# A change to a kernel

A Trainium2 kernel in Tile. Each change is traced through the code before it is run; then its result is given, and at the end why.

## The inputs

From the reference program:

~~~python
D_MODEL = 1024
BATCH = 1
SEQ = 1024
DEPTH = 1
HEAD_DIM = 64
N_HEADS_NA = 8
N_HEADS_DIL = 8
N_HEADS = N_HEADS_NA + N_HEADS_DIL
D_NA = N_HEADS_NA * HEAD_DIM
D_DIL = N_HEADS_DIL * HEAD_DIM
D_MIX = D_NA + D_DIL
D_FF = 2816
GRID_W = 64
NA_KH = 8
NA_KW = 16
NA_COL_BLOCK = 16
NA_COL_SPAN = 32
DIL_PATTERNS = ((128, 1), (512, 4), (2048, 16))
DIL_QBLOCK = 128
T5_BUCKETS = 32
T5_MAX_DIST = 1024
NORM_EPS = 1e-6
MASK_VALUE = -1e30
kernel_name = 'hybrid_na_dilated_macaron_layer'
_drawn_inputs = setup_inputs
def setup_inputs(seed: int = 0) -> dict:
    key = jax.random.key(seed)
    ks = jax.random.split(key, 20)
    def nrm(k, shape, scale):
        return jax.random.normal(k, shape, jnp.float32) * scale
    def gain(k, shape):
        return 1.0 + 0.05 * jax.random.normal(k, shape, jnp.float32)
    return {
        'x': nrm(ks[0], (BATCH, SEQ, D_MODEL), 1.0),
        'ffn1_pre_g': gain(ks[1], (DEPTH, D_MODEL)),
        'ffn1_w_gate': nrm(ks[2], (DEPTH, D_MODEL, D_FF), D_MODEL ** -0.5),
        'ffn1_w_up': nrm(ks[3], (DEPTH, D_MODEL, D_FF), D_MODEL ** -0.5),
        'ffn1_w_down': nrm(ks[4], (DEPTH, D_FF, D_MODEL), D_FF ** -0.5),
        'ffn1_post_g': gain(ks[5], (DEPTH, D_MODEL)),
        'mix_pre_g': gain(ks[6], (DEPTH, D_MODEL)),
        'w_qkv': nrm(ks[7], (DEPTH, D_MODEL, 3 * D_MIX), D_MODEL ** -0.5),
        'na_rel_bias': nrm(ks[8], (DEPTH, N_HEADS_NA, 2 * NA_KH - 1, 2 * NA_KW - 1), 0.5),
        't5_rel_bias': nrm(ks[9], (N_HEADS_DIL, T5_BUCKETS), 0.5),
        'na_out_g': gain(ks[10], (DEPTH, D_NA)),
        'dil_out_g': gain(ks[11], (DEPTH, D_DIL)),
        'w_out': nrm(ks[12], (DEPTH, D_MIX, D_MODEL), D_MIX ** -0.5),
        'mix_post_g': gain(ks[13], (DEPTH, D_MODEL)),
        'ffn2_pre_g': gain(ks[14], (DEPTH, D_MODEL)),
        'ffn2_w_gate': nrm(ks[15], (DEPTH, D_MODEL, D_FF), D_MODEL ** -0.5),
        'ffn2_w_up': nrm(ks[16], (DEPTH, D_MODEL, D_FF), D_MODEL ** -0.5),
        'ffn2_w_down': nrm(ks[17], (DEPTH, D_FF, D_MODEL), D_FF ** -0.5),
        'ffn2_post_g': gain(ks[18], (DEPTH, D_MODEL)),
    }
def setup_inputs(seed=0):
    import zlib
    import numpy as np
    out = dict(_drawn_inputs(seed))
    spreads = {}
    factors = {'ffn2_post_g': 3.675}
    for name, (base, spread) in spreads.items():
        noise = np.random.default_rng([zlib.crc32(name.encode()), seed]).standard_normal(out[name].shape)
        drawn = base * np.exp(spread * noise) if base else spread * noise
        out[name] = jnp.asarray(drawn.astype(out[name].dtype))
    for name, factor in factors.items():
        out[name] = (out[name] * factor).astype(out[name].dtype)
    return out
~~~

## The kernel

This version passes the check below. Parts that the changes do not touch are left out, as marked.

~~~python
from collections import deque
from contextlib import ExitStack
import numpy as np
import concourse.bass as bass
import concourse.tile as tile
from concourse import mybir
from concourse.masks import make_identity
F32 = mybir.dt.float32
F32R = mybir.dt.float32r
I32 = mybir.dt.int32
AF = mybir.ActivationFunctionType
ALU = mybir.AluOpType
PSUM = bass.MemoryType.PSUM
SP, POOL, DVE, ACT = [getattr(mybir.EngineType, e) for e in ("SP", "Pool", "DVE", "Activation")]
SEQ, D, DFF = 1024, 1024, 2816
P, T = 128, 512
KD = D // P
NF, NPAIR = DFF // P, DFF // P // 2
EPS = 1e-6
NEG = -1e30
NP = 4
VW = 130
RW = 132
# ... lines 24 to 26 left out
PASSES = ((A11, B11), (A12, B21), (S2, T2), (S1, T1), (S4, B22), (S3, T3), (A22, T4))
# ... lines 28 to 31 left out
        self.todo = deque()
        self.units, self.fillers = deque(), deque()
        self.left, self.rate, self.debt = 0, 0, 0
        self.steps, self.sums, self.pace = deque(), deque(), 1
# ... lines 36 to 62 left out
    def fill(self, n):
        for _ in range(min(n, len(self.fillers))):
            self.fillers.popleft()()
    def behind(self, f, *engines):
        with ExitStack() as st:
            for e in engines:
                st.enter_context(self.tc.issue_after(next(
                    i for i in reversed(self.nc.cur_bb.bb.instructions) if i.engine == e)))
            f()
class Weights:
    def __init__(self, c, srcs):
        self.c, self.srcs, self.raw, self.ready = c, deque(srcs), deque(), deque()
    def fetch(self):
        if self.srcs:
            raw = self.c.wp.tile([P, 1024], F32, tag="raw", name="wraw", bufs=2)
            self.c.nc.sync.dma_start(raw, self.srcs.popleft())
            self.raw.append(raw)
    def prepare(self):
        c, nc = self.c, self.c.nc
        raw = self.raw.popleft()
        hi, lo = [c.wp.tile([P, 1024], F32R, tag=t, name="w" + t, bufs=4) for t in ("hi", "lo")]
# ... lines 84 to 87 left out
    def next(self, ready=2):
# ... lines 89 to 93 left out
def rstd_turns(c, ss, n, more=None):
    nc, k = c.nc, ss.shape[1]
    h, y, e = [c.small.tile([P, 4], F32, tag=t, name=t)[:, :k] for t in ("v", "y", "e")]
    def begin():
        if more is not None:
            nc.vector.scalar_tensor_tensor(h, ss, 0.5 / n, more, op0=ALU.mult, op1=ALU.add)
        else:
            x = ss
            if len(ss.shape) == 3:
                nc.vector.tensor_add(h, ss[:, :, 0], ss[:, :, 1])
                x = h
            nc.vector.tensor_scalar(h, x, 0.5 / n, 0.5 * EPS, op0=ALU.mult, op1=ALU.add)
        nc.vector.tensor_scalar(y.bitcast(I32), h.bitcast(I32), 1, None, op0=ALU.logical_shift_right)
        nc.vector.tensor_scalar(y.bitcast(I32), y.bitcast(I32), -1.0, float(0x5F3759DF - 2**22 - 2**31),
                                op0=ALU.mult, op1=ALU.add)
# ... lines 109 to 116 left out
def rstd_of(c, ss, n, more=None):
    y, turns = rstd_turns(c, ss, n, more)
# ... lines 119 to 125 left out
def transpose_in(c, x, hi, lo, tag="tr", pool=None):
    nc = c.nc
    ps = (pool or c.pst).tile([P, 4, P], F32, tag=tag, name="trp")
# ... lines 129 to 132 left out
class Operand:
    def __init__(self, c, gain, which):
        self.c, self.gain, self.x, self.parts, self.wait, self.open = c, gain, {}, {}, deque(), 0
# ... lines 136 to 138 left out
    def second(self):
        for b in (S1, S2, S3, S4, A22):
            self.x[b] = [self.c.xb.tile([P, 4, T], F32R, tag=f"x{b}{i}", name=f"x{b}{i}") for i in range(2)]
# ... lines 142 to 144 left out
    def squares(self, ts, xs, junk=None):
        c = self.c
        ss = c.small.tile([P, 4], F32, tag="ss", name="ss")
        xns = [None if junk is not None else c.xp.tile([P, D], F32, tag="xn", name="xn", bufs=c.xn) for _ in ts]
        for i, (x, xn) in enumerate(zip(xs, xns)):
            sumsq(c, x, ss[:, i:i + 1], xn if junk is None else junk)
        return ts, xs, xns, ss
    def scale(self, ts, xs, xns, ss):
        r = rstd_of(self.c, ss[:, :len(ts)], D)
        for i, n in enumerate(zip(ts, xs, xns)):
            self.c.sums.append(lambda i=i, n=n: self.tile(*n, r[:, i:i + 1]))
    def tile(self, t, x, xn, r):
        c, nc = self.c, self.c.nc
        if xn is None:
            xn = c.xp.tile([P, D], F32, tag="xn", name="xn", bufs=c.xn)
        nc.vector.scalar_tensor_tensor(xn, x, r, self.gain, op0=ALU.mult, op1=ALU.mult)
        a1, a2 = xn[:, :T], xn[:, T:]
        if t < 4:
            nc.gpsimd.dma_start(self.saved[t], xn)
            self.parts[t] = deque(((A11, a1), (A12, a2)))
        else:
            self.wait.append((t, a1, a2))
            self.sums()
    def sums(self):
# ... lines 169 to 172 left out
        t, a1, a2 = self.wait.popleft()
        x1 = c.xp.tile([P, D], F32, tag="x1", name="x1", bufs=c.deep)
# ... lines 175 to 178 left out
        add, sub = nc.vector.tensor_add, nc.vector.tensor_sub
# ... lines 180 to 183 left out
    def put(self, t):
        for i in range(5 if t >= 4 else 2):
            self.c.steps.append(lambda: self.one(t))
    def one(self, t):
        while not self.parts.get(t):
            self.c.sums.popleft()()
        b, src = self.parts[t].popleft()
        cols = slice(t % 4 * P, t % 4 * P + P)
# ... lines 192 to 204 left out
def nat_mm(c, acc, x, t, k, ws, start, stop):
    sl, cols = slice(t * P, (t + 1) * P), slice(k % 2 * T, k % 2 * T + T)
    hi, lo = ws[k // 2]
# ... lines 208 to 215 left out
def nat_weights(c, ready=2):
    return [c.w.next(ready) for _ in range(2)]
def nat_fillers(c, x, part, halves):
    for g in halves:
        ws = []
        for t in range(4):
            acc = []
            for k in range(4):
                def filler(g=g, t=t, k=k, ws=ws, acc=acc):
                    ws.extend(() if ws else nat_weights(c, 1))
                    acc.extend(() if acc else [nat_bank(c)])
# ... lines 227 to 229 left out
                c.fillers.append(filler)
    return ws
class RightSums:
    def __init__(self, c, pairs):
        self.c, self.pairs, self.r = c, pairs, {}
    def load(self, i):
        c = self.c
        if i < len(self.pairs):
            r = self.r[i] = c.tj.tile([P, 4, T], F32, tag="r", name="tr")
            l, u = self.pairs[i][0]
            c.nc.sync.dma_start(r[:, 0:4:3, :], l)
            c.nc.sync.dma_start(r[:, 1:3, :], u)
    def steps(self):
        return [lambda: self.load(0)] + [lambda i=i: self.c.behind(lambda: self.sums(i), DVE)
                                                for i in range(len(self.pairs))]
    def sums(self, i):
        nc, r = self.c.nc, self.r.pop(i)
        nc.vector.tensor_sub(r[:, 0:2], r[:, 1:3], r[:, 0:2])
        nc.vector.tensor_sub(r[:, 2], r[:, 2], r[:, 0])
        nc.vector.tensor_sub(r[:, 3], r[:, 3], r[:, 2])
        nc.gpsimd.dma_start(self.pairs[i][1].rearrange("j p x -> p j x"), r)
        self.load(i + 1)
# ... lines 252 to 258 stand in the diff
            r = self.raw[b] = c.wg.tile([P, 4, T], F32, tag="r", name="wraw")
# ... lines 260 to 268 stand in the diff
    def mm(self, ps, w, i, a, go_on=False, cols=slice(0, T)):
        hi, lo = w
        xhi, xlo = self.op.x[a]
        for k in range(4):
            sl = slice(k * P, (k + 1) * P)
            mm3(self.c, ps[:, cols], hi[:, i, sl], lo[:, i, sl], xhi[:, k, cols], xlo[:, k, cols],
                not go_on and k == 0, k == 3, go_on)
            if k % 2:
                self.c.step()
    def bank(self):
        return self.c.psm.tile([P, T], F32, tag="mm", name="mmp")
    def keep(self, ps, tag):
        s = self.c.sp.tile([P, T], F32, tag=tag, name=tag)
        self.c.nc.scalar.copy(s, ps)
        return s
# ... lines 284 to 294 stand in the diff
        self.fetch_left(1)
    def ahead(self, begun=(), ready=None):
        c, nc = self.c, self.c.nc
        late = None
        self.begun = dict(enumerate(begun))
        if 0 not in self.w:
            self.split_left(0)
        for b in range(self.early):
# ... lines 303 to 315 stand in the diff
                s1 = None if b >= len(begun) else a
                if s1 is not None:
                    a = self.bank()
                self.mm(a, w, 1, A12, s1 is None)
                self.sink.first(b, a, True, *(() if s1 is None else (s1,)))
            c.tick()
        if ready:
            c.behind(self.begin, DVE, ACT)
        late()
    def save(self, b, a):
        self.kept[b], s1 = self.c.dr.tile([P, T], F32, name="s1d"), self.keep(a, "s1")
        self.c.nc.gpsimd.dma_start(self.kept[b], s1)
        return s1
    def prepare(self, b):
# ... lines 330 to 332 left out
        r, w = self.raw.pop(b), self.w.setdefault(b, {})
        t2 = self.c.wt.tile([P, 1, T], F32, tag="t", name="traw")
        def direct():
            if b >= self.early:
                w["g"] = self.split(r[:, 0:4:3, :], "g")
# ... lines 338 to 340 left out
        def second():
            w[T2] = self.split(t2, "t", self.c.wt)
        def sums():
            w[T1] = self.split(r[:, 0:2, :], "m")
        def rest():
            w[B22] = self.split(r[:, 2:4, :], "n")
            self.fetch(b + 2)
        return direct, second, sums, rest
    def begin(self):
        direct, second, *self.more = self.prepare(0)
        direct()
        second()
# ... lines 353 to 355 left out
    def run(self, final=None):
        c, nc, sp = self.c, self.c.nc, self.c.sp
        last = None
        for b in range(self.n):
            w, early = self.w.pop(b), b < self.early
            direct, second, sums, rest = self.prepare(b + 1)
# ... lines 362 to 408 left out
class GatePairs:
# ... lines 410 to 413 left out
    def first(self, b, ps, keep, s1=None):
# ... lines 415 to 424 left out
    def tile(self):
        return self.c.cp.tile([P, T], F32, tag="g1", name="sg", bufs=3)
    def second(self, b, ps, u2):
        c, nc = self.c, self.c.nc
        sg = self.sg.pop(b)
        if u2 is None:
            g = sg
            nc.vector.tensor_mul(g, ps, sg)
        else:
            t = c.cp.tile([P, T], F32, tag="t", name="sgt", bufs=1)
            nc.sync.dma_start(t, sg)
            g = self.tile()
            nc.vector.tensor_add(g, ps, u2)
            nc.vector.tensor_mul(g, g, t)
        nc.gpsimd.dma_start(self.g[A12 if b % 2 else A11][b // 2], g)
        self.got[b, 0] = g
    def last(self, b, gate, up):
# ... lines 442 to 448 left out
        a11, a12, a21, a22 = [self.got.pop(k) for k in ((b - 1, 0), (b, 0), (b - 1, 1), (b, 1))]
# ... lines 450 to 456 left out
            nc.gpsimd.dma_start(self.g[k][i], v)
class Passes:
    def __init__(self, c, n, left, right, take, last=None):
        self.c, self.left, self.right, self.take = c, left, right, take
        self.own = not isinstance(left, Operand)
        groups = [list(range(i, min(i + 4, n))) for i in range(0, n, 4)]
        self.groups = [groups] * 6 + [last or groups]
# ... lines 464 to 483 stand in the diff
            nc.vector.tensor_sub(w[side][:, 1, :m], raw[:, :m], w[side][:, 0, :m].bitcast(F32))
        for j, i in enumerate(ids):
            lhs = [w[0][:, h, j, :] for h in range(2)] if self.own else [h[:, i, :] for h in self.left.x[a]]
            self.ready.append((lhs, [w[-1][:, h, j, :] for h in range(2)]))
    def run(self, *which, upto=6):
        c = self.c
        for p in which:
            chained = PASSES[p][0] in CHAINED
# ... lines 492 to 494 left out
            for gi, g in enumerate(groups):
                while self.todo and self.todo[0][0] <= upto and len(self.ready) < len(g) + 3:
                    self.fetch()
                ops = [self.ready.popleft() for _ in g]
                end = gi == len(groups) - 1
                for t in range(4):
# ... lines 501 to 503 left out
                    for j, ((ahi, alo), (bhi, blo)) in enumerate(ops):
# ... lines 505 to 513 left out
def combine(c, halves, rows, wide=False):
    nc = c.nc
    w = 4 * VW if wide else T
    first = c.ha.tile([P, 4, 2, w], F32, tag="ha", name="ha")
    second = c.second = c.hb.tile([P, 4, 2, w], F32, tag="hb", name="hb")
# ... lines 519 to 551 left out
class Finish:
    def __init__(self, c, src, dst, gain, op):
        self.c, self.src, self.dst, self.gain, self.op = c, src, dst, gain, op
# ... lines 555 to 558 left out
    def load(self):
        c = self.c
        self.xt = [c.xp.tile([P, D], F32, tag="xl", name="xl", bufs=4) for _ in range(4)]
        for t in range(4):
            c.nc.sync.dma_start(self.xt[t], self.src[4 + t])
        self.q = c.small.tile([P, 4], F32, tag="q", name="q", bufs=1)
    def end(self, t, h):
# ... lines 566 to 569 left out
        for g, queue in enumerate((nc.sync, nc.scalar)):
            sl = slice(g * T, g * T + T)
            nc.vector.scalar_tensor_tensor(x[:, sl], h[:, sl], r, x[:, sl], op0=ALU.mult, op1=ALU.add)
            queue.dma_start(self.dst[t][:, sl], x[:, sl])
    def scale(self, t0, n):
        r = rstd_of(self.c, self.ss[:, t0:t0 + n], D)
        self.r = {**getattr(self, "r", {}), **{t0 + i: r[:, i:i + 1] for i in range(n)}}
    def rest(self, ts, h):
        c, nc = self.c, self.c.nc
        xs = [c.xp.tile([P, D], F32, tag="x", name="x") for t in ts]
        for t, x in zip(ts, xs):
            nc.gpsimd.dma_start(x, self.src[t])
        def add(t, x):
            nc.vector.scalar_tensor_tensor(x, h(t), self.r[t], x, op0=ALU.mult, op1=ALU.add)
            nc.gpsimd.dma_start(self.dst[t], x)
        c.sums.extend([lambda: None] * 2 + [lambda t=t, x=x: add(t, x) for t, x in zip(ts, xs)])
        if self.op is not None:
            c.sums.append(lambda: self.op.norm(ts, xs))
def bias_consts():
    d = np.arange(-255, 256)
    def bucket(rel):
        n = np.abs(rel)
        large = 8 + (np.log(np.maximum(n, 1) / 8.0) / np.log(128.0) * 8).astype(np.int64)
        large = np.minimum(large, 15)
        return np.where(rel > 0, 16, 0) + np.where(n < 8, n, large)
    onehot = np.zeros((32, 1022), np.float32)
    onehot[bucket(d), np.arange(511)] = 1.0
    onehot[bucket(4 * d), 511 + np.arange(511)] = 1.0
    lncount = np.empty((1, 1022), np.float32)
    lncount[0, :511] = np.where(np.abs(d) <= 64, 0.0, NEG)
    cnt = (np.abs(d) <= 64).astype(np.int64) + (d % 4 == 0)
    lncount[0, 511:] = np.where(cnt > 0, np.log(np.maximum(cnt, 1)), NEG)
    c = np.arange(P) % 8
    e = np.arange(8)
    m = np.zeros((P, 16, 3, 8), np.float32)
# ... lines 605 to 638 stand in the diff
    def first(self, b, ps, keep):
        self.put(b, 0, 0, ps)
    def second(self, b, ps, u2):
        c = self.c
        k = c.cp.tile([P, T], F32, tag="g1", name="k")
        c.nc.vector.tensor_add(k, ps, u2)
        self.put(b, 1, 0, k)
    def last(self, b, q, k):
        self.put(b, 0, 1, q)
        self.put(b, 1, 1, k)
    def put(self, b, kind, h, x):
        c, nc = self.c, self.c.nc
        p = QK_ORDER[b]
        e = c.sp.tile([P, 2, T], F32R, tag="qk", name="qk", bufs=c.qkbufs)
        strip = kind == 0 and p < NP
        parts = [e[:, 0], e[:, 1]]
        if kind and p >= NP:
            x = x.rearrange("p (t c) -> p c t", c=4)
            parts = [e[:, j].rearrange("p (c t) -> p c t", c=4) for j in range(2)]
        if kind == 0:
            sc = e[:, 1].bitcast(F32)
            if strip:
                nc.scalar.activation(sc.rearrange("p (s r c) -> p r s c", r=8, s=8),
                                     x.rearrange("p (r s c) -> p r s c", r=8, s=8), AF.Copy, scale=0.125)
            else:
                nc.scalar.activation(sc, x, AF.Copy, scale=0.125)
            x = sc
        nc.scalar.copy(parts[0], x)
        nc.vector.tensor_sub(parts[1], x, parts[0].bitcast(F32))
        d = c.qk[p][kind]
        if not strip and not (kind and p >= NP):
            nc.gpsimd.dma_start(d[:, :, h * T:(h + 1) * T], e.bitcast(F32))
            return
        for j in range(2):
            if strip:
                dst = d[:, j].rearrange("p (s r c) -> p s (r c)", s=8, r=16)[:, :, h * 64:h * 64 + 64]
                nc.gpsimd.dma_start(dst, e[:, j].bitcast(F32).rearrange("p (s x) -> p s x", s=8))
            else:
                dst = d[:, j].rearrange("p (c h t) -> p h c t", c=4, h=2)[:, h]
                nc.gpsimd.dma_start(dst, parts[j].bitcast(F32))
# ... lines 679 to 701 left out
        for _, _, _, neg, ex, out in self.rows:
# ... lines 703 to 712 left out
def dil_values(c, pool, p, n):
# ... lines 714 to 716 left out
    v, at = c.v[1], c.v[1].offset + (p - NP) * VW
# ... lines 718 to 730 left out
class DilPair:
# ... lines 732 to 752 left out
    def unit(self, hd, st, q, g, part, quad, un, po):
# ... lines 754 to 756 left out
        first = quad * 4 + un * 2
        def scores():
# ... lines 759 to 762 left out
            for j in range(2):
# ... lines 764 to 771 left out
                else:
# ... lines 773 to 775 left out
                    x0 = k0 - blk * P + 128
# ... lines 777 to 782 left out
                neg = self.ob[:, blk, VW + hd:VW + hd + 1] if part else self.sa[:, blk, hd:hd + 1]
                u.rows.append((out, bias, sj, neg, ex, pj))
        def outs():
            if un == 0:
                po.append(c.pso.tile([P, 4, 65], F32, tag="o", name="po"))
# ... lines 788 to 811 left out
    def merge(self):
# ... lines 813 to 816 left out
        na, nb = sa, obn[:, :, VW:RW]
# ... lines 818 to 826 left out
        def sums():
# ... lines 828 to 847 left out
def put_values(c, g, t, x):
    for i in range(2):
        if g:
            dst = c.v[1].rearrange("(m c i) f -> m i c f", c=4, i=16)[2 * t + i]
        else:
            dst = c.v[0].rearrange("(s r c) f -> r s c f", s=8, r=16)[2 * t + i]
        c.nc.gpsimd.dma_start(dst, x[i * 64:i * 64 + 64])
def na_bias(c, p, hd):
    nb = c.gp.tile([P, 2, 384], F32, tag="g", name="nb")
# ... lines 857 to 866 left out
def na_unit(c, p, hd, s, og, vs, st, nb, stt, po, done):
# ... lines 868 to 871 left out
    def scores():
        ps = c.pss.tile([P, 512], F32, tag="s", name="sp")
        pv = ps[:, :n * P].rearrange("p (r e) -> p r e", r=16)
# ... lines 875 to 884 left out
    def outs():
        if i4 == 0:
            po.append(c.pso.tile([P, 4, 65], F32, tag="o", name="po"))
# ... lines 888 to 901 left out
class GroupNorm:
    def __init__(self, c, og, b0, gain, strip, ot):
        self.c, self.og, self.b0, self.gain, self.strip, self.ot = c, og, b0, gain, strip, ot
    def squares(self, cols, part=0):
# ... lines 906 to 914 left out
        self.r, turns = rstd_turns(self.c, self.ss if parts == 2 else self.ss[:, :, 0], 512)
        return turns
    def scale(self):
        def one(i):
            o = self.og[:, self.b0 + i, :]
            self.c.nc.vector.scalar_tensor_tensor(o, o, self.r[:, i:i + 1], self.gain, op0=ALU.mult, op1=ALU.mult)
        return [lambda i=i: one(i) for i in range(4)]
    def put(self, i):
        c, nc, b, ot = self.c, self.c.nc, self.b0 + i, self.ot
        o = self.og[:, b, :]
        if not self.strip:
            hi, lo = [ot[b // 4][:, j, :, b % 4 * P:b % 4 * P + P] for j in range(2)]
            transpose_in(c, o, hi, lo)
            return
        ps = c.pst.tile([P, 4, P], F32, tag="tr", name="trp")
        for j in range(4):
            nc.tensor.transpose(ps[:, j, :], o[:, j * P:(j + 1) * P], c.ident)
        for hf in range(2):
            src = ps[:, :, hf * 64:hf * 64 + 64].rearrange("p k (r c) -> p k r c", r=8)
            hi, lo = [ot[hf][:, j].rearrange("p k (r s c) -> p k r s c", r=8, s=8)[:, :, :, b, :] for j in range(2)]
            nc.scalar.copy(hi, src)
            nc.vector.tensor_sub(lo, src, hi.bitcast(F32))
def layer(tc, a, out):
    nc = tc.nc
    c = Ctx(tc)
    with ExitStack() as ctx:
        def pool(name, bufs, stack=ctx, **kw):
            return stack.enter_context(tc.tile_pool(name=name, bufs=bufs, reuse_waits="tile", **kw))
        def sub():
            return ctx.enter_context(ExitStack())
# ... lines 945 to 947 left out
        def ordered(*more):
            return tc.manual_schedule(engines={mybir.EngineType.PE, *more})
        c.dr = pool("dr", 1, space=bass.MemoryType.DRAM)
# ... lines 951 to 954 left out
        c.gab = [c.dr.tile([8, P, 640], F32, name=f"gab{i}") for i in range(2)]
        c.nb = c.dr.tile([8, P, 16, 24], F32, name="nb")
        c.qk = [[c.dr.tile([P, 2, SEQ], F32, name=f"qk{p}_{k}") for k in range(2)] for p in range(8)]
        c.v = [c.dr.tile([SEQ, 4 * VW], F32, name=f"v{g}") for g in range(2)]
        c.ob = [c.dr.tile([SEQ, RW], F32, name=f"ob{g}") for g in range(4)]
        x1 = [c.dr.tile([P, D], F32, name=f"x1_{t}") for t in range(8)]
        x2 = [c.dr.tile([P, D], F32, name=f"x2_{t}") for t in range(8)]
        x0 = [a["x"][t * P:(t + 1) * P, :] for t in range(8)]
        o = [out[t * P:(t + 1) * P, :] for t in range(8)]
        ts1, tsv, ts2 = [[c.dr.tile([4, P, T], F32, name=f"ts{w}_{i}") for i in range(n)]
                         for w, n in (("1", NPAIR), ("v", 4), ("2", NPAIR))]
        def right(w, ts, where):
            def get(i):
                q = {k: ts[i][j] for j, k in enumerate((T1, T3, T2, T4))}
                for (g, u), k in zip(((0, 0), (0, 1), (1, 1)), (B11, B21, B22)):
                    ch = where(i)[u]
                    q[k] = w[g, ch // 2][:, ch % 2 * T:ch % 2 * T + T]
                return q
            return get
        get1, get2 = [right(w, ts, lambda i: (2 * i, 2 * i + 1)) for w, ts in ((a["wd1"], ts1), (a["wd2"], ts2))]
        getv = right(a["wv"], tsv, lambda i: (i, i + 4))
        def down_sums(w, ts):
            return RightSums(c, [([w[g, i].rearrange("p (j x) -> p j x", j=2) for g in range(2)], ts[i])
                                 for i in range(NPAIR)]).steps()
        def value_sums(w, ts):
            return RightSums(c, [([w[g, i // 2:i // 2 + 3:2, :, i % 2 * T:i % 2 * T + T].rearrange("j p x -> p j x")
                                   for g in range(2)], ts[i]) for i in range(4)]).steps()
        def plan(n, at):
            c.flush()
# ... lines 984 to 991 stand in the diff
        def prep_pool(stack, gains, xn=2, deep=1):
            c.deep = deep
# ... lines 994 to 1006 stand in the diff
            e = sub()
            early_pools(e)
            if begin:
                left_pool(e)
                pg.start()
            begun = begin(pg) if begin else ()
            plan(pg.early, turns)
            r = sub()
            def ready(prep=prep):
                c.flush()
                prep.close()
                c.wg, c.tj, c.wt = [pool(n, b, r, side="right") for n, b in (("wg", 2), ("tj", 1), ("wt", 1))]
                pg.fetch(0)
                pg.fetch(1)
            pg.ahead(begun, ready)
# ... lines 1022 to 1031 stand in the diff
                                 [[0, 1], [2, 3], [4, 5, 6, 7, 8, 9, 10]] if pre is None else None))
                q = pool("praw", 4, r, side="right")
                w0 = c.hb.tile([P, 2, 2, 2, T], F32R, tag="hb", name="pw0")
                w1 = [c.xa.tile([P, 4, T], F32R, tag=f"x{A11}{i}", name="pw1").rearrange("p (h m) x -> p h m x", h=2)
                      for i in range(2)]
                for w2 in ([w0[:, i] for i in range(2)], w1):
                    ps[0].fetch(w2, [q.tile([P, 2, T], F32, tag="x", name="praw") for _ in range(2)])
                r.close()
            pg.run(final)
            w.close()
            prep, ps = prep2, ps[0]
            c.xp = pool("post", 1, w)
            m = sub()
            c.pw, c.pr, c.ha, c.tj = pool("pw", 5, w), pool("pr", 4, w), pool("ha", 1, w), pool("tj", 1, m)
            fin = Finish(c, src, dst, load_gain(c, post, "post"), None)
            hs = {}
            def rows(t, h):
                hs[t] = h.rearrange("p a b -> p (a b)")
                if pre is None and t >= 4:
                    fin.end(t, hs[t])
            ps.take = combine(c, fin.half, rows)
            spread(more, 36)
            c.todo[7] = lambda f=c.todo[7]: (f(), c.behind(
                lambda: nc.scalar.activation(fin.gain, fin.gain, AF.Copy, scale=0.5), ACT))
            ps.run(0, 1, 2, 3, 4)
            c.flush()
            m.close()
            if pre is None:
                prep_pool(prep, [])
                plan(24, {0: [lambda: fin.scale(0, 4), lambda: fin.rest([0, 1], hs.get)],
                          6: [lambda: fin.rest([2, 3], hs.get)], 12: [fin.load]})
            else:
                gain, = prep_pool(prep, [(pre, "pre")])
# ... lines 1065 to 1071 stand in the diff
            return op, fin, hs, prep
        heads = [(p, hd) for p in QK_ORDER for hd in range(2)]
        pairs, loaded = {}, deque()
        def load_head():
            if not heads:
                return
            p, hd = heads.pop(0)
            third = p >= NP and (2 * (p - NP) + hd) % 3 == 2
            st = load_stack(c, p, hd, c.op if third else c.stk)
# ... lines 1081 to 1083 left out
            loaded.append((pairs[p], st, g))
        def next_head():
            if len(loaded) < 2 + (len(heads) > 9):
                load_head()
            return loaded.popleft()
        def queued(f):
            c.behind(f, SP, POOL)
        s1, s2, xas = sub(), sub(), sub()
        gemm_psum(s1)
        c.xa = pool("xa", 1, xas, side="right")
        prep = sub()
        with ExitStack() as order:
            order.enter_context(ordered(DVE, ACT))
            c.deep, c.xn = 2, 3
            c.xp = pool("xp", 2, prep, side="right")
            def load(ts, queues):
                for t, q in zip(ts, queues):
                    xs[t] = c.xp.tile([P, D], F32, tag="x", name="x", bufs=4)
                    q.dma_start(xs[t], x0[t])
            xs = {}
            load((0, 1), (nc.sync, nc.scalar))
            op0 = Operand(c, load_gain(c, a["ffn1_pre_g"], "pre"), 0)
            def begin(pg):
                load((2, 3), (nc.scalar, nc.sync))
                def drain():
                    while c.sums:
                        c.sums.popleft()()
                def norm(*ts):
                    op0.scale(*n[ts])
# ... lines 1113 to 1117 left out
                pg.split_left(0)
# ... lines 1119 to 1121 left out
                pg.split_left(1)
                acc, s1 = [pg.bank() for _ in range(2)], []
                for b in range(2):
                    pg.mm(acc[b], pg.w[b], 0, A11, cols=slice(0, 256))
# ... lines 1126 to 1129 left out
                for b in range(2):
                    pg.mm(acc[b], pg.w[b], 0, A11, cols=slice(256, 512))
                    s1.append(pg.save(b, acc[b]))
                    if b:
                        op0.one(1)
                load((4, 5), (nc.gpsimd, nc.gpsimd))
                op0.one(2)
                op0.one(3)
                order.close()
                order.enter_context(ordered())
# ... lines 1140 to 1171 stand in the diff
            c.flush()
            e.close()
            prep.close()
# ... lines 1175 to 1181 stand in the diff
            vp.take = combine(c, lambda t, g, h: None, vrows, True)
            nc.sync.dma_start(c.second[:, :, 0], vs1.rearrange("t p x -> p t x"))
# ... lines 1184 to 1190 stand in the diff
            vp.run(6)
            e.close()
            c.sp, c.cp, c.qkbufs = pool("sp", 2, w), pool("cp", 2, w), 3
            for n in ("stk", "gp"):
                setattr(c, n, pool(n, 2, s2, side="right"))
            c.vp = pool("vp", 1, s2, side="right")
            def first_bias():
                by_residue(nc.gpsimd.tensor_copy, loaded[0][2][:, 0], loaded[0][2][:, 2])
            plan(8, {5: [lambda: queued(load_head)], 7: [lambda: queued(load_head), lambda: queued(first_bias)]})
            pg.run()
            w.close()
            qkv.close()
            s1.close()
        dil, na = [[[a["wo"][g, i] for i in ii] for g in range(2)] for ii in ((0, 1), (2, 3))]
        c.w = Weights(c, dil[1] + dil[0] + na[1] + na[0] + dil[1] + na[1])
        s7, s3, s4, s5 = sub(), sub(), sub(), sub()
        ogp = pool("og", 1, s3, side="right")
        og = c.og = [ogp.tile([P, 8, 512], F32, name=f"og{g}") for g in range(2)]
        for n, b in (("at", 2), ("pp", 4), ("ptp", 3)):
            setattr(c, n, pool(n, b, s4, side="right"))
        for n, b, st in (("pst", 2, s7), ("pss", 2, s5), ("pso", 2, s5), ("psm", 2, s5)):
            setattr(c, n, pool(n, b, st, space=PSUM))
        gd = c.at.tile([P, D], F32, tag="gd", name="gd", bufs=1)
        nc.sync.dma_start(gd[:, 0:512], a["na_out_g"].broadcast_to([P, 512]))
        nc.sync.dma_start(gd[:, 512:D], a["dil_out_g"].broadcast_to([P, 512]))
        c.cmask = c.at.tile([P, 384], F32, tag="cmask", name="cmask", bufs=1)
# ... lines 1217 to 1220 left out
        def attended():
            ops.close()
# ... lines 1223 to 1228 left out
            def begin():
                xo["ws"] = nat_fillers(c, ot[0], xo["part"], (1, 0))
                c.rate = (len(c.fillers) - 3) / c.left
# ... lines 1232 to 1239 left out
        early = [GroupNorm(c, og[0], 4 * quad, gd[:, :512], True, None) for quad in range(2)]
# ... lines 1241 to 1249 left out
        with ordered(DVE, ACT):
# ... lines 1251 to 1270 left out
            for p in range(NP):
                for hd in range(2):
                    vs, st, nb = next_head()
# ... lines 1274 to 1286 left out
            turns, scales = early[1].root(), early[1].scale()
            for i, put in enumerate(puts):
                first = turns[2 * i:2 * i + 2] if i < 2 else scales[i - 2:i - 1]
# ... lines 1290 to 1302 left out
        with ordered():
# ... lines 1304 to 1307 left out
            prep = sub()
# ... lines 1309 to 1312 left out
            pg = gate_pairs(3, op, a["wg2"], a["wu2"], 10)
            fin = Finish(c, x1, x2, p2, op)
            hs = [part, hs1p.tile([P, 4, D], F32, name="hs")]
            A = lambda *ts: lambda: fin.rest(ts, lambda t: hs[t // 4][:, t % 4, :])
            U = lambda t: lambda: op.put(t)
            def sink(h, t, g, ps):
                cols = slice(g * T, (g + 1) * T)
# ... lines 1320 to 1387 left out
~~~

## The check

Each version is built for the chip and then run in the instruction-level simulator with its race detector on. The run must end, and the outputs must be finite and agree with the reference within bounds. A version can fail by a data race, a semaphore race, a deadlock, NaN or inf, wrong values, a read of memory that it has not written, or a refusal by the build. The simulator fills memory that was never written with NaN and refuses most reads of bytes that still belong to an earlier tile. Tile gives a tile its slot at its first write; tiles of one tag take their slots in the order in which the code first writes them, while other ready work may be reordered; a deadlock over slots is found when the kernel is built.

## Change 1, to the kernel above

~~~diff
--- before.py
+++ after.py
@@ -252,7 +252,7 @@
 class PairGemm:
     def __init__(self, c, op, srcs, early, sink):
         self.c, self.op, self.srcs, self.early, self.sink = c, op, srcs, early, sink
-        self.n, self.raw, self.w, self.kept = len(srcs), {}, {}, {}
+        self.n, self.raw, self.w, self.kept, self.place, self.raws = len(srcs), {}, {}, {}, None, None
     def fetch(self, b):
         c, nc = self.c, self.c.nc
         if b < self.n:
@@ -260,9 +260,10 @@
             left, up = [s.rearrange("p (i x) -> p i x", i=2) for s in self.srcs[b]]
             nc.sync.dma_start(r[:, 0:4:3, :], left)
             nc.sync.dma_start(r[:, 1:3, :], up)
-    def split(self, raw, tag, pool=None):
+    def split(self, raw, tag, pool=None, place=None):
         c, nc = self.c, self.c.nc
-        hi, lo = [(pool or c.wr).tile(list(raw.shape), F32R, tag=tag + p, name="w" + p) for p in ("hi", "lo")]
+        hi, lo = place() if place else [(pool or c.wr).tile(list(raw.shape), F32R, tag=tag + p, name="w" + p)
+                                        for p in ("hi", "lo")]
         nc.scalar.copy(hi, raw)
         nc.vector.tensor_sub(lo, raw, hi.bitcast(F32))
         return hi, lo
@@ -284,11 +285,11 @@
     def fetch_left(self, b):
         if b < min(self.early, self.n):
             c = self.c
-            self.raw[b] = c.wg.tile([P, 2, T], F32, tag="g", name="graw")
+            self.raw[b] = (self.raws or c.wg).tile([P, 2, T], F32, tag="raw" if self.raws else "g", name="graw")
             c.nc.sync.dma_start(self.raw[b], self.srcs[b][0].rearrange("p (i x) -> p i x", i=2))
     def split_left(self, b):
         if b < self.early:
-            self.w[b] = self.split(self.raw.pop(b), "g")
+            self.w[b] = self.split(self.raw.pop(b), "g", None, None if b % 3 else self.place)
             self.fetch_left(b + 2)
     def start(self):
         self.fetch_left(0)
@@ -303,13 +304,16 @@
             if ready and b == self.early - 1:
                 ready()
             w = self.w.pop(b)
-            if b + 1 not in self.w:
+            later = self.place and b == 1
+            if b + 1 not in self.w and not later:
                 self.split_left(b + 1)
             a = self.begun.pop(b, None)
             if a is None:
                 a = self.bank()
                 self.mm(a, w, 0, A11)
                 self.save(b, a)
+            if later:
+                c.behind(lambda: self.split_left(b + 1), ACT, DVE)
             if late:
                 late()
             def late(b=b, a=a, w=w):
@@ -464,20 +468,32 @@
         if self.own:
             self.groups[0] = [groups[0][:2], groups[0][2:]] + groups[1:]
         self.todo = deque((p, g[j:j + 2]) for p in range(7) for g in self.groups[p] for j in range(0, len(g), 2))
-        self.ready = deque()
+        self.ready, self.places, self.loaded, self.raws = deque(), deque(), deque(), None
+    def load(self, raw):
+        p, ids = self.todo[len(self.loaded)]
+        for j, i in enumerate(ids):
+            self.c.nc.sync.dma_start(raw[:, j], self.right(i)[PASSES[p][1]])
+        self.loaded.append(raw)
     def fetch(self, w=None, raws=()):
         c, nc = self.c, self.c.nc
-        p, ids = self.todo.popleft()
+        p, ids = self.todo[0]
         a, b = PASSES[p]
         m, raws = len(ids), deque(raws)
+        if self.places:
+            w = [self.places.popleft()()]
+            if not self.loaded:
+                self.load(self.raws.tile([P, 2, T], F32, tag="raw", name="praw"))
+        self.todo.popleft()
         if w is None:
             w = c.pr.tile([P, 1 + self.own, 2, 2, T], F32R, tag="w", name="pw")
             w = [w[:, side] for side in range(1 + self.own)]
         for side in range(1 + self.own):
-            raw = raws.popleft() if raws else c.pw.tile([P, 2, T], F32, tag="raw", name="praw")
+            loaded = bool(self.loaded)
+            raw = (self.loaded or raws).popleft() if self.loaded or raws else c.pw.tile([P, 2, T], F32, tag="raw",
+                                                                                       name="praw")
             if side < self.own:
                 nc.sync.dma_start(raw[:, :m], self.left[a][ids[0]:ids[0] + m].rearrange("i p x -> p i x"))
-            else:
+            elif not loaded:
                 for j, i in enumerate(ids):
                     nc.sync.dma_start(raw[:, j], self.right(i)[b])
             nc.scalar.copy(w[side][:, 0, :m], raw[:, :m])
@@ -605,34 +621,52 @@
     m[:, :, 0] = np.where(e[None] >= c[:, None], 0.0, NEG)[:, None]
     m[:, :, 2] = np.where(e[None] < c[:, None], 0.0, NEG)[:, None]
     return onehot, lncount, m.reshape(P, 384)
-def build_bias(c, rel, t5, onehot, lncount):
-    nc = c.nc
+def bias_steps(c, rel, t5, onehot, lncount, bp):
+    nc, g = c.nc, c.nc.gpsimd
     stk = c.dr.tile([8, 8, 15, 24], F32, name="stk")
     tab = c.dr.tile([2, 8, T], F32, name="tab")
-    t5t = c.bp.tile([32, 8], F32, tag="b0", name="t5t")
-    nc.gpsimd.dma_start(t5t, t5.rearrange("h b -> b h"))
-    for i in range(2):
-        oh = c.bp.tile([P, T], F32, tag="oh", name="oh")
+    kept = {}
+    def load(i):
+        kept["oh"], kept["lc"] = [c.bp.tile([P, T], F32, tag=t, name=t) for t in ("oh", "lc")]
         cols = slice(511 * i, 511 * i + 511)
-        nc.gpsimd.dma_start(oh[:32, :511], onehot[:, cols])
-        lc = c.bp.tile([P, T], F32, tag="lc", name="lc")
-        nc.gpsimd.dma_start(lc[:8, :511], lncount[:, cols].broadcast_to([8, 511]))
+        g.dma_start(kept["oh"][:32, :511], onehot[:, cols])
+        g.dma_start(kept["lc"][:8, :511], lncount[:, cols].broadcast_to([8, 511]))
+    def begin():
+        c.bp = bp()
+        kept["t5"] = c.bp.tile([32, 8], F32, tag="t5", name="t5t")
+        g.dma_start(kept["t5"], t5.rearrange("h b -> b h"))
+        kept["neg"] = c.bp.tile([P, 384], F32, tag="neg", name="neg")
+        g.memset(kept["neg"], NEG)
+        load(0)
+    def table(i):
+        oh, lc = kept["oh"], kept["lc"]
         ps = c.pst.tile([P, 4, P], F32, tag="tr", name="tabp").rearrange("p a b -> p (a b)")
-        nc.tensor.matmul(ps[:8, :511], t5t, oh[:32, :511], start=True, stop=True)
+        nc.tensor.matmul(ps[:8, :511], kept["t5"], oh[:32, :511], start=True, stop=True)
         nc.vector.tensor_add(lc[:8, :511], ps[:8, :511], lc[:8, :511])
-        nc.gpsimd.dma_start(tab[i, :, :511], lc[:8, :511])
-        g = c.gab[i]
-        dst = bass.AP(tensor=g.tensor, offset=g.offset, ap=[[P * 640, 8], [641, P], [1, 511]])
-        nc.gpsimd.dma_start(dst, tab[i, :, :511].unsqueeze(1).broadcast_to([8, P, 511]))
-    neg = c.bp.tile([P, T], F32, tag="oh", name="neg")
-    nc.gpsimd.memset(neg[:, :384], NEG)
-    nc.gpsimd.dma_start(c.nb.rearrange("h p r e -> p h (r e)"), neg[:, :384].unsqueeze(1).broadcast_to([P, 8, 384]))
-    for cc in range(8):
-        nc.gpsimd.dma_start(stk[cc], rel[:, :, 7 - cc:31 - cc])
-    for r in range(16):
+        g.dma_start(tab[i, :, :511], lc[:8, :511])
+        if i == 0:
+            load(1)
+    def shift(h):
+        for i in range(2):
+            x = c.gab[i]
+            dst = bass.AP(tensor=x.tensor, offset=x.offset + h * P * 640, ap=[[641, P], [1, 511]])
+            g.dma_start(dst, tab[i, h:h + 1, :511].broadcast_to([P, 511]))
+    def fill(h):
+        g.dma_start(c.nb[h:h + 2].rearrange("h p r e -> p h (r e)"),
+                    kept["neg"].unsqueeze(1).broadcast_to([P, 2, 384]))
+    def shifted(cc):
+        g.dma_start(stk[cc], rel[:, :, 7 - cc:31 - cc])
+    def rows(r):
         r0 = min(max(r - 4, 0), 8)
-        nc.gpsimd.dma_start(c.nb[:, r * 8:r * 8 + 8, r0:r0 + 8, :].rearrange("h c r e -> c h (r e)"),
-                            stk[:, :, r0 - r + 7:r0 - r + 15, :].rearrange("c h r e -> c h (r e)"))
+        g.dma_start(c.nb[:, r * 8:r * 8 + 8, r0:r0 + 8, :].rearrange("h c r e -> c h (r e)"),
+                    stk[:, :, r0 - r + 7:r0 - r + 15, :].rearrange("c h r e -> c h (r e)"))
+    at = {0: [begin], 1: [lambda: table(0)], 2: [lambda: table(1)]}
+    for n in range(8):
+        for first, f in ((1, shifted), (4, shift), (10, lambda n: rows(2 * n)), (10, lambda n: rows(2 * n + 1))):
+            at.setdefault(first + n, []).append(lambda f=f, n=n: f(n))
+    for n in range(4):
+        at[n + 3].append(lambda n=n: fill(2 * n))
+    return {k: [lambda f=f: c.behind(f, POOL, DVE) for f in fs] for k, fs in at.items()}
 class QKPairs:
     def __init__(self, c):
         self.c = c
@@ -984,8 +1018,8 @@
             def turn(fs):
                 return lambda: [f() for f in fs]
             c.todo.extend(turn(at.get(i, ())) for i in range(n))
-        def one_a_turn(steps, n, first):
-            plan(n, {first + i: [f] for i, f in enumerate(steps)})
+        def one_a_turn(steps, n, first, more):
+            plan(n, {i: steps[i - first:i - first + 1] * (i >= first) + more.get(i, []) for i in range(n)})
         def spread(steps, n, skip=0):
             m, n = len(steps), n - skip
             plan(n + skip, {skip + k: steps[m * k // n:m * (k + 1) // n] for k in range(n)})
@@ -994,13 +1028,14 @@
             c.xp = pool("xp", 2, stack, side="right")
             c.xn = xn
             return [load_gain(c, *g) for g in gains]
-        def early_pools(stack, n=3):
-            c.wr, c.sp = pool("wr", 3, stack), pool("sp", n, stack)
+        def early_pools(stack, n=3, wr=3):
+            c.wr, c.sp = pool("wr", wr, stack), pool("sp", n, stack)
         def left_pool(stack, **kw):
             c.wg = pool("wg", 2, stack, **kw)
         def gate_pairs(which, op, wg, wu, early):
             return PairGemm(c, op, [(wg[f], wu[f]) for f in range(NF)], early, GatePairs(c, which))
-        def ffn(which, op, prep, pg, get, turns, sums, more, post, pre, src, dst, begin=None):
+        def ffn(which, op, prep, pg, get, turns, sums, more, post, pre, src, dst, begin=None,
+                tables=lambda *x: {}, tail=lambda *x: {}):
             w = sub()
             c.xb = pool("xb", 1, w)
             op.second()
@@ -1022,10 +1057,12 @@
             e.close()
             c.wr, c.cp, c.sp = pool("wr", 1, w), pool("cp", 2, w), pool("sp", 2, w)
             pg.begin_rest()
-            one_a_turn(sums, NF, NF - 3 - len(sums))
+            bt = sub()
+            one_a_turn(sums, NF, NF - 3 - len(sums), tables(pool, bt))
             prep2, ps = sub(), []
             def final():
                 c.flush()
+                bt.close()
                 r.close()
                 c.hb = pool("hb", 1, prep2, side="right")
                 ps.append(Passes(c, NPAIR, pg.sink.g, get, None,
@@ -1065,7 +1102,7 @@
                 op = fin.op = Operand(c, gain, which)
                 U = lambda t: lambda: op.put(t)
                 plan(24, {0: [lambda: fin.scale(0, 4), lambda: fin.rest([0, 1], hs.get)], 8: [U(0)],
-                          9: [lambda: fin.rest([2, 3], hs.get)], 10: [U(1)], 17: [U(2)], 19: [U(3)]})
+                          9: [lambda: fin.rest([2, 3], hs.get)], 10: [U(1)], 17: [U(2)], 19: [U(3)], **tail(prep, op)})
             ps.run(5, 6)
             c.flush()
             w.close()
@@ -1140,32 +1177,50 @@
                 return s1
             F = lambda *ts: lambda: op0.norm(ts, [xs[t] for t in ts])
             L, U = (lambda *ts: lambda: load(ts, [nc.gpsimd] * 2)), (lambda t: lambda: op0.put(t))
-            op, fin, hs, prep = ffn(1, op0, prep, gate_pairs(1, op0, a["wg1"], a["wu1"], 9), get1,
-                                    {0: [F(4, 5), L(6, 7)], 2: [U(4)], 3: [F(6, 7), U(5)], 5: [U(6)], 6: [U(7)]},
-                                    down_sums(a["wd1"], ts1), value_sums(a["wv"], tsv),
-                                    a["ffn1_post_g"], a["mix_pre_g"], x0, x1, begin)
-            qkv, w, e = sub(), sub(), sub()
-            c.xb = pool("xb", 1, qkv)
-            op.second()
             vs1 = c.dr.tile([4, P, 4 * VW], F32, name="vs1")
-            c.pr, c.pw, c.vt = pool("pr", 3, e), pool("pw", 2, e), pool("vt", 2, e)
-            U = lambda t: lambda: op.put(t)
-            A = lambda *ts: lambda: fin.rest(ts, hs.get)
+            vp, vts, early = [], [], []
             def vearly(p, t, ps):
-                v = c.vt.tile([P, 4 * VW], F32, tag="v", name="vt")
-                nc.gpsimd.memset(v.rearrange("p (h f) -> p h f", f=65)[:, :, 64:65], 1.0)
+                v = vts[(p + t + 3 * p) % 4]
                 nc.scalar.copy(by_head(v), ps.rearrange("p (h f) -> p h f", f=64))
                 if p == 0:
                     nc.gpsimd.dma_start(vs1[t], v)
                 else:
                     put_values(c, 0, t, v)
-            vp = Passes(c, 4, op, getv, vearly)
-            left_pool(prep, side="right")
+            def values_ahead(stack, op):
+                vp.append(Passes(c, 4, op, getv, vearly))
+                raws, first = pool("pv", 2, stack, side="right"), pool("pf", 1, stack, side="right")
+                def place():
+                    return first.tile([P, 1, 2, 2, T], F32R, tag="w", name="pw")[:, 0]
+                def load():
+                    vp[0].raws = raws
+                    vp[0].places.append(place)
+                    early.extend((place, raws))
+                    for i in range(2):
+                        vp[0].load(raws.tile([P, 2, T], F32, tag="raw", name="praw"))
+                return {13: [load], 20: [lambda: vp[0].fetch()]}
+            op, fin, hs, prep = ffn(1, op0, prep, gate_pairs(1, op0, a["wg1"], a["wu1"], 9), get1,
+                                    {0: [F(4, 5), L(6, 7)], 2: [U(4)], 3: [F(6, 7), U(5)], 5: [U(6)], 6: [U(7)]},
+                                    down_sums(a["wd1"], ts1), value_sums(a["wv"], tsv),
+                                    a["ffn1_post_g"], a["mix_pre_g"], x0, x1, begin,
+                                    lambda pool, e: bias_steps(c, a["na_rel_bias"], a["t5_rel_bias"], a["onehot"],
+                                                               a["lncount"], lambda: pool("bp", 1, e)), values_ahead)
+            qkv, w, e = sub(), sub(), sub()
+            c.xb = pool("xb", 1, qkv)
+            op.second()
+            vp, = vp
+            pr, c.vt = pool("pr", 2, e), pool("vt", 1, e)
+            vp.places.extend([lambda: pr.tile([P, 1, 2, 2, T], F32R, tag="w", name="pw")[:, 0]] * 3)
+            for i in range(4):
+                vts.append(c.vt.tile([P, 4 * VW], F32, tag=f"v{i}", name="vt"))
+                nc.gpsimd.memset(vts[i].rearrange("p (h f) -> p h f", f=65)[:, :, 64:65], 1.0)
+            U = lambda t: lambda: op.put(t)
+            A = lambda *ts: lambda: fin.rest(ts, hs.get)
             pg = PairGemm(c, op, [(a["wqk"][p], a["wqk"][8 + p]) for p in QK_ORDER], 8, QKPairs(c))
-            plan(8, {0: [lambda: fin.scale(4, 4), A(4, 5)], 4: [U(4)], 5: [lambda: queued(pg.start)]})
+            pg.place, pg.raws = (lambda: early[0]().rearrange("p h m x -> h p m x")), early[1]
+            plan(8, {0: [lambda: fin.scale(4, 4), A(4, 5)], 4: [U(4), lambda: queued(pg.start)], 7: [lambda: pg.split_left(0)]})
             vp.run(0, 1, upto=1)
             e.close()
-            early_pools(e, 2)
+            early_pools(e, 2, 2)
             c.qkbufs = 2
             plan(8, {0: [A(6, 7), U(5)], 3: [U(6)], 5: [U(7)]})
             pg.ahead()
@@ -1175,7 +1230,6 @@
             xas.close()
             c.wr, c.wt, c.wg = pool("wr", 1, w), pool("wt", 1, w), pool("wg", 2, w)
             c.pr, c.pw, c.ha, c.hb = pool("pr", 3, e), pool("pw", 3, e), pool("va", 1, e), pool("vb", 1, e)
-            c.bp = pool("bp", 2, e)
             def vrows(t, h):
                 for g in range(t < 4, 2):
                     put_values(c, g, t, h[:, g])
@@ -1184,7 +1238,6 @@
             vp.run(2, 3)
             pg.fetch(0)
             pg.fetch(1)
-            build_bias(c, a["na_rel_bias"], a["t5_rel_bias"], a["onehot"], a["lncount"])
             vp.run(4, 5)
             pg.begin()
             pg.begin_rest()
~~~

### Trace

1. The hunks, in order.
- `PairGemm.__init__`: new fields `place`, `raws`.
- `split`, `fetch_left`, `split_left`: raw left weights may come from `self.raws`, tag "raw"; hi/lo come from `place()` when `b % 3 == 0`.
- `ahead`: with `place` set, `split_left(2)` moves behind the first matmul of b=1.
- `Passes`: new `load`, `places`, `loaded`, `raws`.
- `build_bias` becomes `bias_steps`: pool "bp" (bufs 1; tags t5, neg, oh, lc), PSUM tag "tr", DRAM `tab`, `stk`, `c.gab`, `c.nb`, spread over turns 0 to 17.
- `one_a_turn`, `early_pools`, `ffn`: new arguments, stack `bt`, turns 13 and 20 from `tail`.
- Layer body: pools "pv" (2), "pf" (1), "pr" (2), "vt" (1, four tags), "wr" (2); `vearly` indexes `vts`; the old bias call goes.

2. `vts` index. `(p + t + 3 * p) % 4` equals `(t + 4p) % 4`, which is `t`. With p=0 and p=1, t=0..3, each tile is written twice. The ones column `64:65` is set once by the `memset`, before `vp.run(0, 1, upto=1)`. The second `nc.scalar.copy` into `vts[t]` follows the DMA that reads that same tile into `vs1[t]`, a write-after-read on one tile, which Tile tracks. The body of `by_head` is left out. The odd index is harmless.

3. Count of `vp` fetches. `left` is an `Operand`, so `own` is False. n=4 gives one group [0..3], so `todo` holds two entries per pass: (0,[0,1]), (0,[2,3]), (1,[0,1]), (1,[2,3]), then pass 2.
- Turn 13: `load` twice. `len(self.loaded)` is 0, then 1, so raws R0 and R1 hold entries 0 and 1. Pass 0 uses B11, a slice of `wv` itself.
- Turn 20: fetch 1 takes the pf place and pops R0. `loaded` was true, so no second DMA.
- `run(0)`: ready has 2, below 7. Fetch 2 uses pr tile 1 and R1 (ready 4). Fetch 3 uses pr tile 2; `loaded` is empty, so `load` reads `todo[0]`, entry (1,[0,1]), before the `popleft` (ready 6). Fetch 4 uses pr tile 3, entry (1,[2,3]) (ready 8).
- 1+3 places match four fetches with p ≤ 1. Later passes find `places` empty and use `c.pr` and `c.pw`, reopened before `vp.run(2, 3)`.

4. Slots of "pr": three tiles, two slots. Tile 3 waits for tile 1, which pass 0 reads in its matmuls for all four t. Tile 3's `nc.scalar.copy` is traced before the pass-0 evacuation copies on ScalarE. Could a cycle form through PSUM? `ordered()` with no argument lists only PE, so ScalarE and VectorE may be reordered and the evacuations can pass the blocked copy. The `tick`/`step` code is left out. Whether `ordered()` is the mode in force here rests on line `order.enter_context(ordered())`, still open under `with ExitStack() as order`. On that line no cycle is forced. The passing code had three slots for four tiles, so one tile also waited there; now only tile 3 waits, since pf supplies the third slot.

5. Tag "raw" in pv, two slots, order of first writes: R0, R1, R2 (fetch 3), R3 (fetch 4), G0, G1 (turn 4), then G2 onward. R2 waits for R0's readers (fetch 1 split, free). R3 waits for R1's readers (pr tile 1, free). G0 waits for R2's readers (pr tile 2, free slot). G1 waits for R3's readers, which wait on pass 0. `queued(pg.start)` is traced at turn 4, after pass 0's four t. All waits point backward in trace order. Both shapes are [128,2,512] F32, 4 KiB per partition.

6. Slot of "pf", one slot, 8 KiB. Users: fetch 1, then `split_left` for b=0, 3, 6. The view [P,2,2,T] rearranged to `h p m x` unpacks as hi and lo, each [P,2,T], matching `raw`; partitions stay on dim 0. `split_left(0)` at turn 7 waits for pass 0 only. If turn 7 were still pending at the next `plan`, its `c.flush()` runs it before `ahead` tests `0 not in self.w`.

7. Slots of "wr", now two per tag, opened after `e.close()`. b=0 pf; b=1 slot A; b=2 slot B; b=3 pf; b=4 A; b=5 B; b=6 pf; b=7 A. `split_left(b+1)` is traced at the top of trip b, before `late()` of trip b−1. So w[b−1], w[b], w[b+1] are live together: three places. Trip 2: w3 takes pf from w0, whose last matmul (`late` of trip 0) was traced in trip 1. Trip 3: w4 takes A from w1, last read in trip 2. Trip 6: w7 takes A from w4, last read in trip 5. Trip 7: `8 < 8` fails, nothing is split. Each wait is on earlier PE work.

8. Gate pairs of both ffns keep `place` None, so `later` is falsy and the old path holds. In ffn 2 `tables` and `tail` give `{}`.

9. Bias steps. NF is 22 turns; keys reach 1+7, 4+7, 10+7=17, all below 22. `at[n + 3]` for n=0..3 uses keys 3..6, made by `shifted` (keys 1..8). Order of DRAM writes and reads:
- `tab[0]` turn 1, `tab[1]` turn 2; `shift` reads from turn 4.
- `stk` written turns 1..8; `fill` covers heads 0..7 in turns 3..6; `rows` runs turns 10..17 for r=0..15.
The Trainium skill, "DMA: Bandwidth & Descriptors", states that a shared queue does not order DMAs, so the order must come from tile dependencies. `stk`, `tab` and `c.nb` are `c.dr` tiles accessed through their own views, each writer traced before its reader.

10. `shift` addressing. Offset h·128·640; last element 127·641+510 = 81917, below 81920. It stays inside head h. Rows are 511 long at step 641, so no element is named twice. The source repeats, which that page allows. Readers come at `load_head`, far later in trace.

11. "oh" and "lc" in one slot. `load(1)` allocates after table 0's matmul, add and store are traced; `table` binds `oh, lc` before the call. `load(1)` runs inside `behind(…, POOL, DVE)`, whose edges point to earlier instructions. "neg" has its own tag and lives until turn 6. `bt.close()` follows `c.flush()` in `final`; bp opens after cp and sp on the same side and closes before `w`. The `c.pst` matmul starts with `start=True`, 511 columns, one bank; VectorE takes one PSUM input.

12. Space. New in the ffn tail: pv 8 KiB and pf 8 KiB; bp about 5.6 KiB. Saved later: pr 8 KiB, pw, wg and one wr slot pair. `tj` closes before `prep_pool`. The total needs left-out lines and cannot be formed. pv and pf join `prep` after xp and close with it, after `pg.ahead()`.

13. Weighing. No printed line forces a failure. The residual risks are space in the ffn tail and a slot cycle at pr tile 3. The riskiest new access is the reuse of the pf slot, closed by `None if b % 3 else self.place`, which keeps three live places. The forecast is a pass.

Verdict before the run: it passes the check (chance of passing: 72 in 100).

### Result

The version passed the check.

## Why change 1 passed

A near version deadlocked:

~~~text
DeadlockException: Deadlock detected!
Tile pw_5656 (needed by I-5658, InstTensorTensor from kernel.py::268) is waiting for a slot of tag 'w' of pool 'pf' (bufs=1); all of that tag's slots are held by pw_5655.
Tile xn_5786 (needed by I-5788, InstActivation from kernel.py::125) is waiting for a slot of tag 'xn' (without tag= or offset=, a tile's tag is its name) of pool 'xp' (bufs=2); all of that tag's slots are held by xn_5517, xn_5785.
Tile x1_5973 (needed by I-5974, InstDMACopy from kernel.py::175) is waiting for a slot of tag 'x1' (without tag= or offset=, a tile's tag is its name) of pool 'xp' (bufs=1); all of that tag's slots are held by x1_5828.
[cut]
~~~

From that version to this one:

~~~diff
--- before.py
+++ after.py
@@ -1217,5 +1217,5 @@
             A = lambda *ts: lambda: fin.rest(ts, hs.get)
             pg = PairGemm(c, op, [(a["wqk"][p], a["wqk"][8 + p]) for p in QK_ORDER], 8, QKPairs(c))
-            pg.place, pg.raws = (lambda: [early[0]()[:, i] for i in range(2)]), early[1]
+            pg.place, pg.raws = (lambda: early[0]().rearrange("p h m x -> h p m x")), early[1]
             plan(8, {0: [lambda: fin.scale(4, 4), A(4, 5)], 4: [U(4), lambda: queued(pg.start)], 7: [lambda: pg.split_left(0)]})
             vp.run(0, 1, upto=1)
~~~

The weakest place is pool "pf": `pool("pf", 1, …)` gives tag "w" one slot, and every call of `place()` allocates a new tile. `split` needs both halves alive at once, because `nc.vector.tensor_sub(lo, raw, hi.bitcast(F32))` reads `hi` while it first writes `lo`.

The near version had `[early[0]()[:, i] for i in range(2)]`, which calls `place()` twice, so `hi` and `lo` lie in different tiles. The message shows it: pw_5656, needed by the InstTensorTensor I-5658, waits for a slot of "pf" held by pw_5655. Line 268, which the message names, is that `tensor_sub` in `split`; it writes `lo`, so pw_5656 is the `lo` tile and pw_5655, numbered just before it, is the `hi` tile. The rule, from code and message: a slot is given at the first write and freed only after the holder's last use. Here the waiting write is itself a reader of the holder, so no schedule frees the slot. The "xn" and "x1" waits are likely consequences. The deadlock is found while building, so no program exists.

This version has `early[0]().rearrange("p h m x -> h p m x")`: one call, one 8192-byte tile, with `hi` and `lo` as views of it. The slot then passes from the fetch at turn 20 to b=0, 3 and 6, each waiting only on matmuls traced earlier. The simulator pass settles nothing about the chip.

The trace in hindsight. Steps 6 and 7 decided it: one "pf" tile unpacked as `hi` and `lo`, and three places for three live weight sets. One statement in step 7 was false for one trip: for b=1, `later` traces `split_left(2)` after the first matmul, not at the top of the trip. It still comes before `late()`, so the count of three places holds.

Step 6 took one allocation per user without counting the calls of `place()`. Step 13 credited `None if b % 3 else self.place`, which the deadlocked version also has; the single call is what separates them.

Steps 2, 4 and 5 rested on left-out lines (`by_head`, `tick`/`step`, the position of turn 4), and step 12 could not form the space total. The result settles that the space fits and that the third "pr" tile closes no slot cycle.

To carry over. When a change hands tiles out through a callback that allocates from a one-slot tag, count the calls per use. With both taken from that one-slot tag, an instruction that reads one result and writes the other needs both as views of a single tile.
